# A change to a kernel

A Trainium2 kernel in raw Bass. Each change is traced through the code before it is run; then its result is given, and at the end why.

## The inputs

From the reference program:

~~~python
D_MODEL = 1024
BATCH = 1
SEQ = 512
DEPTH = 2
CHUNK = 64
HEAD_DIM = 64
NORM_EPS = 1e-6
D_FF = 2816
A_HEADS = 4
A_LEFT_CHUNKS = 8
A_REL_PAST = 128
A_REL_SIZE = CHUNK + A_REL_PAST
B_HEADS = 4
B_CONV = 4
C_Q_HEADS = 8
C_KV_HEADS = 2
C_WINDOW = 128
C_WINDOW_CHUNKS = C_WINDOW // CHUNK
ROPE_THETA = 10000.0
N_BRANCH = 3
N_ADA = 9
A_W = A_HEADS * HEAD_DIM
B_W = B_HEADS * HEAD_DIM
C_QW = C_Q_HEADS * HEAD_DIM
C_KVW = C_KV_HEADS * HEAD_DIM
IN_SIZES = (A_W, A_W, A_W, 3 * B_W, B_W, B_HEADS, B_HEADS, C_QW, C_KVW, C_KVW, N_BRANCH * D_MODEL)
IN_TOTAL = 3 * A_W + 4 * B_W + 2 * B_HEADS + C_QW + 2 * C_KVW + N_BRANCH * D_MODEL
F32 = jnp.float32
kernel_name = 'hybrid_chunk_causal_encoder_block'
_drawn_inputs = setup_inputs
def setup_inputs(seed: int = 0) -> dict:
    key = jax.random.key(seed)
    ks = jax.random.split(key, 24)
    def nrm(k, shape, scale):
        return jax.random.normal(k, shape, jnp.float32) * scale
    def gain(k, shape):
        return 1.0 + 0.05 * jax.random.normal(k, shape, jnp.float32)
    dt = jnp.exp(jax.random.uniform(ks[12], (DEPTH, B_HEADS), jnp.float32, math.log(1e-3), math.log(1e-1)))
    return {
        'x': nrm(ks[0], (BATCH, SEQ, D_MODEL), 1.0),
        'c': nrm(ks[1], (BATCH, D_MODEL), 1.0),
        'ada_w': nrm(ks[2], (DEPTH, D_MODEL, N_ADA * D_MODEL), 0.5 * D_MODEL ** -0.5),
        'ada_b': nrm(ks[3], (DEPTH, N_ADA * D_MODEL), 0.1),
        'ffn1_norm_g': gain(ks[4], (DEPTH, D_MODEL)),
        'ffn1_w_in': nrm(ks[5], (DEPTH, D_MODEL, 2 * D_FF), D_MODEL ** -0.5),
        'ffn1_w_out': nrm(ks[6], (DEPTH, D_FF, D_MODEL), D_FF ** -0.5),
        'mix_norm_g': gain(ks[7], (DEPTH, D_MODEL)),
        'mix_w_in': nrm(ks[8], (DEPTH, D_MODEL, IN_TOTAL), D_MODEL ** -0.5),
        'a_rel_bias': nrm(ks[9], (DEPTH, A_HEADS, A_REL_SIZE), 0.5),
        'b_conv_w': nrm(ks[10], (DEPTH, B_CONV, 3 * B_W), B_CONV ** -0.5),
        'b_a_log': jnp.log(jax.random.uniform(ks[11], (DEPTH, B_HEADS), jnp.float32, 1.0, 16.0)),
        'b_dt_bias': dt + jnp.log(-jnp.expm1(-dt)),
        'b_norm_g': gain(ks[13], (DEPTH, HEAD_DIM)),
        'c_sinks': nrm(ks[14], (DEPTH, C_Q_HEADS), 1.0),
        'w_up_a': nrm(ks[15], (DEPTH, A_W, D_MODEL), A_W ** -0.5),
        'w_up_b': nrm(ks[16], (DEPTH, B_W, D_MODEL), B_W ** -0.5),
        'w_up_c': nrm(ks[17], (DEPTH, C_QW, D_MODEL), C_QW ** -0.5),
        'mix_w_out': nrm(ks[18], (DEPTH, D_MODEL, D_MODEL), D_MODEL ** -0.5),
        'ffn2_norm_g': gain(ks[19], (DEPTH, D_MODEL)),
        'ffn2_w_in': nrm(ks[20], (DEPTH, D_MODEL, 2 * D_FF), D_MODEL ** -0.5),
        'ffn2_w_out': nrm(ks[21], (DEPTH, D_FF, D_MODEL), D_FF ** -0.5),
        'final_norm_g': gain(ks[22], (D_MODEL,)),
    }
def setup_inputs(seed=0):
    import zlib
    import numpy as np
    out = dict(_drawn_inputs(seed))
    spreads = {}
    factors = {'ffn1_norm_g': 5.019,
     'mix_norm_g': 3.318,
     'a_rel_bias': 3.478,
     'b_norm_g': 6.765,
     'c_sinks': 46.651,
     'ffn2_norm_g': 5.062}
    for name, (base, spread) in spreads.items():
        noise = np.random.default_rng([zlib.crc32(name.encode()), seed]).standard_normal(out[name].shape)
        drawn = base * np.exp(spread * noise) if base else spread * noise
        out[name] = jnp.asarray(drawn.astype(out[name].dtype))
    for name, factor in factors.items():
        out[name] = (out[name] * factor).astype(out[name].dtype)
    return out
~~~

## The kernel

This version passes the check below. Parts that the changes do not touch are left out, as marked.

~~~python
from contextlib import ExitStack
import numpy as np
import concourse.bass as bass
from concourse import mybir
F32 = mybir.dt.float32
F32R = mybir.dt.float32r
ALU = mybir.AluOpType
ACT = mybir.ActivationFunctionType
AX = mybir.AxisListType
P = 128
D_MODEL, SEQ, DEPTH = 1024, 512, 2
CHUNK, HEAD = 64, 64
D_FF = 2816
EPS = 1e-6
KD = D_MODEL // P
TT = SEQ // P
NCH = SEQ // CHUNK
F_HALF = (12, 10)
KMAX = max(F_HALF)
ADA_FIRST, ADA_LAYER, ADA_MAIN = 16, 72, 56
# ... lines 21 to 26 stand in the diff
U_UP, U_OUT = MIX + M_IN, MIX + M_IN + 8
NEG = -1e30
assert 2 * (sum(F_HALF) * P) == 2 * D_FF and U_OUT + 8 == 2 * SUB
HEAD_OF_SLOT = (0, 2, 1, 3)
# ... lines 31 to 39 left out
    def __init__(self, sem, per_layer, credit=0):
        self.sem, self.per_layer, self.credit = sem, per_layer, credit
    def at(self, layer, n):
        return layer * self.per_layer + (n + self.credit)
def encoder_kernel(nc, a, out):
    ctx = ExitStack()
    with ctx:
        base = [16512]
        def place(name, shape, dt, at=None):
            size = 4 * int(np.prod(shape[1:]))
            size = (size + 31) // 32 * 32
            off = base[0] if at is None else at
            if at is None:
                base[0] += size
            return nc.alloc_sbuf_tensor_at(name, shape, dt, offset=off)
        A0 = base[0]
        base[0] += 65536
        x = place("x", [P, KD, SEQ], F32)
        uh = place("uh", [P, KD, SEQ], F32R)
        ul = place("ul", [P, KD, SEQ], F32R)
        RAW0 = base[0]
        raw = place("raw", [P, RAW, KMAX * P], F32)
        WH0 = base[0]
        wh = place("wh", [P, 2, KMAX * P], F32R)
        wl = place("wl", [P, 2, KMAX * P], F32R)
        ada_raw = place("ada_raw", [P, 2, KD * P], F32)
        ada_sum = place("ada_sum", [P, 6 * 24], F32)
        mod = place("mod", [P, 16], F32)
        gate_sum = place("gate_sum", [P, KD], F32)
        cond = place("cond", [P, KD * P], F32)
        ada_b = place("ada_b", [P, 6 * 24], F32)
        norm_g = place("norm_g", [P, 6, KD], F32)
# ... lines 72 to 77 stand in the diff
        eps = place("eps", [P, 2], F32)
        tri = place("tri", [P, P], F32)
        same_chunk = place("same_chunk", [P, P], F32)
        tri_c = place("tri_c", [P, CHUNK], F32)
        later_c = place("later_c", [P, CHUNK], F32)
        ident_c = place("ident_c", [P, CHUNK], F32)
        level_mask = place("level_mask", [P, LEVELS, CHUNK], F32)
        rot = place("rot", [P, P], F32)
        cos = place("cos", [P, SEQ], F32)
# ... lines 87 to 102 left out
        warm = place("warm", [P, 2], F32)
# ... lines 104 to 106 left out
        first_t = [gate_hold[:, :], ssq[:, :], sq[:, 0, :], sq[:, 1, :]]
        h32 = place("h32", [P, 2, SEQ], F32, A0 + 57344)
        silu_s = place("silu_s", [P, 2, SEQ], F32, A0 + 61440)
# ... lines 110 to 116 stand in the diff
        bp = place("bp", [P, 8, SEQ], F32, W0)
        intra = place("intra", [P, TT, 4, CHUNK], F32, W0 + 16384)
        k_beta = place("k_beta", [P, 2, 4, HEAD], F32, W0 + 20480)
        u_val = place("u_val", [P, TT, 4, HEAD], F32, W0 + 24576)
        wT = place("wT", [P, 2, SEQ], F32, A0)
        k_dec = place("k_dec", [P, TT, 4, HEAD], F32, A0 + 8192)
        st = place("st", [P, NCH + 1, 2, HEAD], F32, A0 + 12288)
        v_beta = place("v_beta", [P, 2, 4, HEAD], F32, A0 + 17408)
        Tm = place("Tm", [P, 8, CHUNK], F32, A0 + 26624)
        Um = place("Um", [P, 8, CHUNK], F32, A0 + 28672)
        Ym = place("Ym", [P, 8, CHUNK], F32, A0 + 30720)
        cT = place("cT", [P, 8, CHUNK], F32, A0 + 20480)
        eg = place("eg", [P, 2, 2, P], F32, A0 + 22528)
# ... lines 130 to 133 left out
        xn = [place(f"xn{d}", [P, SEQ], F32, tails[d]) for d in range(KD)]
        lT = [place("lT0", [P, 8, CHUNK], F32, A0 + 24576), place("lT1", [P, 8, CHUNK], F32, tails[6])]
        dcy = place("dcy", [P, 8, CHUNK], F32, tails[7])
# ... lines 137 to 141 left out
        PS = ctx.enter_context(nc.psum_tensor("PS", [P, 8, SEQ], F32))
        gates_dram = nc.dram_tensor("gates_dram", (24, P, SEQ), F32, kind="Internal").ap()
        def sig(name, per_layer=0, credit=0):
            return Signal(ctx.enter_context(nc.semaphore(name)), per_layer, credit)
        arrived = [sig(f"arrived{j}", 16 * UNITS // RAW) for j in range(RAW)]
        hi_ready = sig("hi_ready", UNITS, RAW)
        lo_ready = sig("lo_ready", UNITS, RAW)
        unit_done = sig("unit_done", UNITS, 2)
        consts_in = sig("consts_in")
        tables_in = sig("tables_in")
        cond_in = sig("cond_in")
        cond_done = sig("cond_done")
        layer_in = sig("layer_in", 16 * 5)
# ... lines 155 to 160 stand in the diff
        mod_done = sig("mod_done", 3)
        gate_sum_done = sig("gate_sum_done", 3)
        gate_mods_done = sig("gate_mods_done", 3)
# ... lines 164 to 166 left out
        rstd_mm = sig("rstd_mm", 3)
# ... lines 168 to 170 left out
        uh_done = sig("uh_done", 24)
        ul_done = sig("ul_done", 24)
# ... lines 173 to 256 left out
        out_done = [sig(f"out_done{j}") for j in range(2)]
        block = ctx.enter_context(nc.Block())
        def out_index(l, sub, half, d):
# ... lines 260 to 274 stand in the diff
                e.wait_ge(lo_ready.sem, n)
                e.dma_start(raw[:, j, 0:K * P], src).then_inc(arrived[j].sem, 16)
            for l in range(DEPTH):
                def ffn(first, name):
                    m0 = first // RAW
                    for half, F in enumerate(F_HALF):
                        start = l == 0 and first == 0 and half == 0
                        if start:
# ... lines 283 to 292 stand in the diff
                        m0 += F // 2
                        with e.Fori(0, 2) as i:
                            for j in range(4):
# ... lines 296 to 304 left out
                with e.Fori(0, 11) as i:
                    for j in range(4):
                        load(l, MIX // RAW + i, j, a["mix_in"][l * 44 + 4 * i + j], KD)
                with e.Fori(0, 2) as i:
                    for j in range(4):
                        load(l, U_UP // RAW + i, j, a["mix_up"][l * 8 + 4 * i + j], KD)
                with e.Fori(0, 2) as i:
                    for j in range(4):
                        load(l, U_OUT // RAW + i, j, a["mix_out"][l * 8 + 4 * i + j], KD)
                ffn(2 * SUB, "ffn2")
            for d in range(KD):
                e.wait_ge(out_ready.sem, d + 1)
                e.dma_start(out[:, d, :], x[:, d, :]).then_inc(out_done[d % 2].sem, 16)
            for j in range(2):
# ... lines 319 to 328 stand in the diff
            def load_unit(l, i, j, u):
                e.wait_ge(ada_step.sem, l * ADA_LAYER + 2 * i + (j + ADA_FIRST - 1))
                e.dma_start(ada_raw[:, j, :], a["ada_w"][u]).then_inc(ada_in[j].sem, 16)
            for l in range(DEPTH):
                with e.Fori(0, ADA_MAIN // 2) as i:
                    for j in range(2):
                        load_unit(l, i, j, l * ADA_LAYER + 2 * i + (ADA_FIRST + j))
                with e.Fori(ADA_MAIN // 2, ADA_LAYER // 2) as i:
                    for j in range(2):
# ... lines 338 to 344 stand in the diff
                    e.wait_ge(lo_ready.sem, n + (1 + RAW))
                for k in ks:
                    if waits is not None:
                        waits(k)
                    for w, v in ((wh, xh), (wh, xl), (wl, xh)):
                        mm = e.matmul(PS[:, bank, :], w[:, j % 2, k * P:(k + 1) * P], v[:, k, :],
# ... lines 351 to 364 stand in the diff
                e.sem_inc(settled.sem, 1)
            def norm(l, s):
                e.wait_ge(ssq_done.sem, ssq_done.at(l, 6 * (s + 1)))
                for t in range(TT):
                    e.matmul(PS[:, 6, t:t + 1], ssq[:, t * P:(t + 1) * P], ones_mean[:, 0:1],
                             start=t == 0, stop=False)
                e.wait_ge(sq_done.sem, sq_done.at(l, 8 * (s + 1)))
                for t in range(TT):
# ... lines 373 to 383 stand in the diff
                for half, F in enumerate(F_HALF):
                    def in_unit(i, j):
                        n = l * UNITS + 4 * i + (n0 + j)
                        f = l * 44 + 2 * i + (base_f + F_HALF[0] * half + j // 2)
                        e.wait_ge((h_done if j % 2 else silu_done).sem, f + 1)
# ... lines 389 to 396 stand in the diff
                        for j in range(4):
                            in_unit(i, j)
                    n0 += 2 * F
                    fs = base_f + (F_HALF[0] if half == 0 else 22)
                    with e.Fori(0, 2) as i:
                        for j in range(4):
                            n = l * UNITS + 4 * i + (n0 + j)
# ... lines 404 to 408 left out
                    n0 += 8
            def mixing(l):
                def proj(m):
                    e.wait_ge(in_done.sem, l * 44 + (m + 1))
                    unit(l, l * UNITS + (MIX + m), m, KD, m % 4, uh, ul)
                at_quarter = [0]
                def gates(quarters):
                    for _ in range(quarters):
                        g, part = divmod(at_quarter[0], 4)
                        at_quarter[0] += 1
                        m = gate_unit(g)
                        if part == 0:
# ... lines 421 to 424 left out
                        unit(l, l * UNITS + (MIX + m), m, KD, gate_bank(g), uh, ul,
                             ks=range(2 * part, 2 * part + 2))
                def proj_a(i, ks=range(KD)):
                    if ks[0] == 0:
# ... lines 429 to 435 stand in the diff
                for k in range(KD):
                    for v, w in ((uh, ab_hi), (ul, ab_hi), (uh, ab_lo)):
                        mm = e.matmul(PS[0:8, 6, :], w[:, k, :], v[:, k, :],
                                      start=(k == 0 and v is uh and w is ab_hi), stop=(k == KD - 1 and w is ab_lo))
                mm.then_inc(ab_mm.sem, 1)
# ... lines 441 to 447 stand in the diff
                        mm.then_inc(ab_tr.sem, 1)
                    e.wait_ge(l2_sq.sem, l2_sq.at(l, i + 1))
                    if i >= 2:
# ... lines 451 to 463 left out
                def run_decay(q):
                    if q:
                        e.wait_ge(tok_done.sem, tok_done.at(l, 2 * q))
                    for r in halves:
                        e.matmul(PS[r, 4 if q else 5, :], later_c[r, :],
                                 ident_c[r, :].unsqueeze(1).broadcast_to([64, 8, CHUNK]), start=True, stop=False,
                                 skip_group_check=True)
                    for ts in range(8):
                        t, s = 2 * q + ts // 4, ts % 4
                        for r in halves:
                            mm = e.matmul(PS[r, 4 if q else 5, ts * CHUNK:(ts + 1) * CHUNK],
                                          sc[r, 4 * t + s:4 * t + s + 1].broadcast_to([64, CHUNK]), tri_c[r, :],
# ... lines 476 to 522 left out
                def rotate(i):
                    if i in (1, 3):
                        e.wait_ge(rope_done.sem, rope_done.at(l, i))
                    e.matmul(PS[:, 2 + i // 4, :], rot[:, :], ct[i][:, :], start=True, stop=True).then_inc(rot_mm.sem, 1)
# ... lines 527 to 693 left out
                for t in range(TT):
# ... lines 695 to 702 left out
                    for kt in range(t + 1):
                        e.wait_ge(pt_done.sem, pt_done.at(l, n_pt + max(kt - 1, 0)))
                        for h in range(4):
                            sh = sco[:, 2 * h:2 * h + 2, :].rearrange("p a n -> p (a n)")
                            mm = e.transpose(PS[:, 4 + kt % 2, h * P:(h + 1) * P], sh[:, kt * P:(kt + 1) * P], ident[:, :])
# ... lines 708 to 711 left out
                    for two in range(2):
                        for kt in range(t + 1):
                            for h in (2 * two, 2 * two + 1):
                                r = slice(64 * (h % 2), 64 * (h % 2) + 64)
                                mm = e.matmul(PS[r, 6, two * P:(two + 1) * P], v_tok[:, kt, h * HEAD:(h + 1) * HEAD],
                                              pT[:, kt, h * P:(h + 1) * P], start=(kt == 0), stop=(kt == t))
# ... lines 718 to 721 left out
                for d in range(KD):
                    n = l * UNITS + (U_UP + d)
                    e.wait_ge(mg_used.sem, l * 8 + (d + 1))
                    e.wait_ge(lo_ready.sem, n + (1 + RAW))
                    for b, ks in enumerate((range(0, 2), range(2, 4), range(4, 8))):
                        for k in ks:
                            for w, v in ((wh, oh), (wh, ol), (wl, oh)):
                                mm = e.matmul(PS[:, 3 * (d % 2) + b, :], w[:, d % 2, k * P:(k + 1) * P], v[:, k, :],
                                              start=(k == ks[0] and w is wh and v is oh),
                                              stop=(k == ks[-1] and w is wl))
                    mm.then_inc(unit_done.sem, 1)
                with e.Fori(0, 2) as i:
                    for j in range(4):
                        n = l * UNITS + 4 * i + (U_OUT + j)
                        e.wait_ge(x_done.sem, l * 40 + 4 * i + (out_index(l, 1, 0, j) + 1))
# ... lines 737 to 742 stand in the diff
                norm(l, 1)
                mixing(l)
                norm(l, 2)
                ffn(l, 2, 2 * SUB)
            norm(DEPTH, 0)
        def steps(e, l, first, count, K, nxt, split, use, but_last=False):
            bodies, m0 = count // 4, first // 4
            def body(i, last):
                for j in range(4):
                    if last and but_last and j == 3:
                        pass
                    elif j < 2:
                        split(l, m0, i, j + 2, K)
                    elif not last:
                        split(l, m0 + 1, i, j - 2, K)
                    elif nxt is not None:
                        split(l, m0 + 1, i, j - 2, nxt)
# ... lines 760 to 767 left out
        def _(e):
            def split(l, m0, i, j, K):
                e.wait_ge(arrived[j].sem, l * (16 * UNITS // RAW) + 16 * i + 16 * (m0 + 1))
                e.wait_ge(unit_done.sem, l * UNITS + 4 * i + (4 * m0 + j + 1))
                e.activation(wh[:, j % 2, 0:K * P], raw[:, j, 0:K * P], ACT.Copy).then_inc(hi_ready.sem, 1)
            def multiplied(l, n, i=0):
                e.wait_ge(unit_done.sem, l * UNITS + 4 * i + (n + 3))
# ... lines 775 to 782 left out
            def root(l, s):
                e.wait_ge(norm_mm.sem, norm_mm.at(l, s + 1))
                e.activation(root_tok[:, :], PS[:, 6, 0:TT], ACT.Sqrt, bias=eps[:, 0:1]).then_inc(root_done.sem, 1)
            def norm(l, s, n):
# ... lines 787 to 789 left out
                for k in range(KD):
                    e.wait_ge(t_done.sem, t_done.at(l, 8 * s + k + 1))
                    e.activation(uh[:, k, :], t_buf[:, k % 4, :], ACT.Identity, bias=mod[:, k:k + 1])\
                        .then_inc(uh_done.sem, 1)
            def ffn(l, s, first, last):
                base_f = 22 * (s // 2)
                for half, F in enumerate(F_HALF):
                    f0 = base_f + F_HALF[0] * half
                    def use_in(i, j):
                        multiplied(l, first + j, i)
                        f = l * 44 + 2 * i + (f0 + j // 2)
                        if j % 2 == 0:
                            e.wait_ge(h_done.sem, f + 1)
                            e.activation(silu_s[:, j // 2, :], PS[:, j // 2, :], ACT.Silu).then_inc(silu_done.sem, 1)
# ... lines 804 to 818 left out
            def mixing(l):
# ... lines 820 to 844 left out
                def ab_nonlinear():
# ... lines 846 to 851 left out
                    e.activation(sc[:, 112:128], sc[:, 96:112], ACT.Ln, bias=eps[:, 1:2]).then_inc(ab_a.sem, 1)
# ... lines 853 to 855 left out
                for m in range(14):
# ... lines 857 to 859 left out
                    if 1 <= m <= 6:
                        e.wait_ge(conv_done.sem, conv_done.at(l, m))
                        e.activation(bp[:, m - 1, :], t_buf[:, (m - 1) % 2, :], ACT.Silu).then_inc(conv_silu.sem, 1)
# ... lines 863 to 919 left out
                for i in range(2):
                    e.activation(bp[:, 6 + i, :], bp[:, 6 + i, :], ACT.Silu).then_inc(on_silu.sem, 1)
# ... lines 922 to 924 left out
                def probs_T(n, banks, dst):
                    e.wait_ge(pt_mm.sem, pt_mm.at(l, n + 1))
                    e.activation(dst, banks, ACT.Copy).then_inc(pt_done.sem, 1)
                n = 0
                for t in range(TT):
                    lo = 0 if t else P
                    e.wait_ge(negmax_done.sem, negmax_done.at(l, t + 1))
                    for h in range(8):
                        e.activation(sco[:, h, lo:256], sco[:, h, lo:256], ACT.Exp, bias=mx[:, 16 + h:17 + h],
                                     accum_out=mx[:, 32 + h:33 + h])
# ... lines 935 to 969 left out
                for t in range(TT):
                    w = (t + 1) * P
                    e.wait_ge(negmax_done.sem, negmax_done.at(l, 4 + t + 1))
                    for h in range(4):
                        sh = sco[:, 2 * h:2 * h + 2, :].rearrange("p a n -> p (a n)")
                        last = e.activation(sh[:, 0:w], sh[:, 0:w], ACT.Exp, bias=mx[:, 16 + h:17 + h],
                                            accum_out=mx[:, 32 + h:33 + h])
# ... lines 977 to 981 left out
                    for kt in range(t + 1):
                        probs_T(n, PS[:, 4 + kt % 2, :], pT[:, kt, :])
# ... lines 984 to 996 left out
                for d in range(KD):
# ... lines 998 to 1004 left out
                    e.activation(uh[:, d, :], up_m[:, 3 + d % 2, :], ACT.Copy).then_inc(mh_done.sem, 1)
                for d in range(KD):
                    if d < KD - 1:
                        ahead(U_OUT + d)
                    if d == 1:
# ... lines 1010 to 1022 stand in the diff
                e.activation(mod[:, k:k + 1], ada_sum[:, k:k + 1], ACT.Identity, bias=ada_b[:, k:k + 1])\
                    .then_inc(first_mods.sem, 1)
                e.wait_ge(mod_done.sem, 1)
                e.activation(scale_eff[:, k:k + 1], ada_sum[:, KD + k:KD + k + 1], ACT.Identity,
                             scale=norm_g[:, 0, k:k + 1], bias=scale_0[:, k:k + 1]).then_inc(first_mods.sem, 1)
                e.wait_ge(first_mods.sem, 2 * k + 2)
                e.wait_ge(xn_done.sem, k + 1)
                if k >= 4:
                    e.wait_ge(ul_done.sem, k - 3)
                e.activation(uh[:, k, :], xn[k][:, :], ACT.Identity, scale=scale_eff[:, k:k + 1], bias=mod[:, k:k + 1])\
# ... lines 1033 to 1045 stand in the diff
                ffn(l, 0, 0, False)
                norm(l, 1, SUB)
                mixing(l)
                norm(l, 2, 2 * SUB)
# ... lines 1050 to 1052 left out
        def _(e):
            TTo, TS, STT = e.tensor_tensor, e.tensor_scalar, e.scalar_tensor_tensor
            def split(l, m0, i, j, K):
                e.wait_ge(hi_ready.sem, l * UNITS + 4 * i + (4 * m0 + j + 1 + RAW))
                TTo(wl[:, j % 2, 0:K * P], raw[:, j, 0:K * P], wh[:, j % 2, 0:K * P], ALU.subtract)\
                    .then_inc(lo_ready.sem, 1)
            def multiplied(l, n, i=0):
                e.wait_ge(unit_done.sem, l * UNITS + 4 * i + (n + 3))
# ... lines 1061 to 1070 left out
            def norm(l, s, n):
                e.wait_ge(ada_step.sem, ada_step.at(l, (0, 32, 56)[s]))
                q, v = bass.ds(l * 3 + s, 1), bass.ds(l * 72 + 24 * s, 16)
                TTo(mod[:, :], ada_sum[:, v], ada_b[:, v], ALU.add).then_inc(mod_done.sem, 1)
                e.wait_ge(mod_done.sem, mod_done.at(l, s + 1))
                STT(out=scale_eff[:, :], in0=mod[:, 8:16], scalar=1.0,
                    in1=norm_g[:, q, :].rearrange("p a n -> p (a n)"), op0=ALU.add, op1=ALU.mult)\
# ... lines 1078 to 1083 left out
                e.wait_ge(rstd_mm.sem, rstd_mm.at(l, s + 1))
                def scaled(k):
                    if k >= 4:
                        e.wait_ge(ul_done.sem, ul_done.at(l, 8 * s + k - 3))
                    STT(out=t_buf[:, k % 4, :], in0=x[:, k, :], scalar=scale_eff[:, k:k + 1], in1=PS[:, 6, :],
                        op0=ALU.mult, op1=ALU.mult).then_inc(t_done.sem, 1)
                scaled(0)
                scaled(1)
                for k in range(KD):
                    e.wait_ge(uh_done.sem, uh_done.at(l, 8 * s + k + 1))
                    STT(out=ul[:, k, :], in0=t_buf[:, k % 4, :], scalar=mod[:, k:k + 1], in1=uh[:, k, :],
                        op0=ALU.add, op1=ALU.subtract).then_inc(ul_done.sem, 1)
                    if k + 2 < KD:
                        scaled(k + 2)
            def ada_unit(l, pair, j, u):
                e.wait_ge(ada_in[j].sem, l * (16 * ADA_LAYER // 2) + 16 * pair + 16)
                STT(out=ada_raw[:, j, :], in0=ada_raw[:, j, :], scalar=1.0, in1=cond[:, :], op0=ALU.mult, op1=ALU.mult,
                    accum_out=ada_sum[:, bass.ds(u, 1)]).then_inc(ada_step.sem, 1)
# ... lines 1102 to 1105 left out
            def gate_mods(l, s):
                e.wait_ge(ada_step.sem, ada_step.at(l, (8, 32, 56)[s]))
                v = bass.ds(l * 72 + (24 * s + 16), KD)
                TTo(gate_sum[:, :], ada_sum[:, v], ada_b[:, v], ALU.add).then_inc(gate_sum_done.sem, 1)
# ... lines 1110 to 1113 left out
            def residual(l, s, half, d, bank):
                STT(out=x[:, d, :], in0=PS[:, bank, :], scalar=gate_eff[:, d:d + 1], in1=x[:, d, :],
                    op0=ALU.mult, op1=ALU.add).then_inc(x_done.sem, 1)
            def ffn(l, s, first, last):
                base_f = 22 * (s // 2)
                for half, F in enumerate(F_HALF):
                    f0 = base_f + F_HALF[0] * half
                    def use_in(i, j):
# ... lines 1122 to 1126 left out
                        TTo(h32[:, j // 2, :], silu_s[:, j // 2, :], PS[:, 2 + j // 2, :], ALU.mult)\
# ... lines 1128 to 1135 left out
                        elif half == 0:
                            ada_next(l, i + ADA_MAIN // 2, j // 2)
                    steps(e, l, first, 2 * F, KD, F, split, use_in)
                    first += 2 * F
                    if half == 0:
                        gate_mods(l, s)
                    def use_out(i, j):
                        multiplied(l, first + j, i)
# ... lines 1144 to 1148 left out
                        elif s == 2 and half == 0 and j % 2:
                            ada_next(l, i + (ADA_MAIN // 2 + 6), j // 2)
                    steps(e, l, first, 8, F, KD if half == 0 or not last else None, split, use_out, half == 1)
                    first += 8
            def mixing(l):
                def ahead(n):
                    split(l, (n + 2) // 4, 0, (n + 2) % 4, KD)
                def ab_decay():
                    e.wait_ge(ab_a.sem, ab_a.at(l, 4))
                    STT(out=sc[:, 192:208], in0=sc[:, 64:80], scalar=0.0, in1=sc[:, 112:128], op0=ALU.max, op1=ALU.add)\
                        .then_inc(ab_v.sem, 1)
                    e.wait_ge(ab_v.sem, ab_v.at(l, 3))
                    STT(out=by_t(0), in0=by_t(192), scalar=-1.0,
# ... lines 1162 to 1168 stand in the diff
                    if m >= 10:
                        i = m - 10
                        e.wait_ge(l2_root.sem, l2_root.at(l, i + 1))
                        e.reciprocal(h32[:, i % 2, :], h32[:, i % 2, :]).then_inc(l2_inv.sem, 1)
                        e.wait_ge(l2_inv.sem, l2_inv.at(l, i + 1))
                        STT(out=bp[:, i, :], in0=bp[:, i, :], scalar=HEAD ** -0.5 if i < 2 else 1.0,
                            in1=h32[:, i % 2, :], op0=ALU.mult, op1=ALU.mult).then_inc(qk_done.sem, 1)
# ... lines 1176 to 1181 left out
                    ahead(MIX + m)
                    if m < 6:
# ... lines 1184 to 1187 left out
                        TS(y, v, conv_w[:, m, 3:4], None, ALU.mult).then_inc(conv_step.sem, 1)
                        for back in (1, 2, 3):
                            e.wait_ge(conv_step.sem, conv_step.at(l, 3 * m + back))
                            STT(out=y[:, back:], in0=v[:, :SEQ - back], scalar=conv_w[:, m, 3 - back:4 - back],
                                in1=y[:, back:], op0=ALU.mult, op1=ALU.add)\
                                .then_inc((conv_step if back < 3 else conv_done).sem, 1)
                    if m == 6:
                        TTo(a_bias[:, :, :], a_bias[:, :, :], a_mask[:, :].unsqueeze(1).broadcast_to([P, 4, 2 * P]),
# ... lines 1196 to 1199 left out
                    if m == 9:
# ... lines 1201 to 1203 left out
                        TTo(by_t(64), sc[:, 32:64].rearrange("p (t s) -> p t s", t=TT)[:, :, 0:4],
                            small[:, 0:4].unsqueeze(1).broadcast_to([P, TT, 4]), ALU.add).then_inc(ab_v.sem, 1)
                gate_mods(l, 1)
                e.wait_ge(ab_a.sem, ab_a.at(l, 7))
                TTo(sc[:, 192:208], sc[:, 16:32], sc[:, 176:192], ALU.mult).then_inc(ab_v.sem, 1)
# ... lines 1209 to 1215 left out
                def differences(q):
                    e.wait_ge(gcb_mm.sem, gcb_mm.at(l, q + 1))
                    TTo(lT[q][:, :, :], ps8(4 if q else 5), sc[:, 128 + 8 * q:136 + 8 * q].unsqueeze(2)
                        .broadcast_to([P, 8, CHUNK]), ALU.subtract).then_inc(diff_done.sem, 1)
# ... lines 1220 to 1229 left out
                def lower(q):
# ... lines 1231 to 1233 left out
                    TTo(lT[q][:, :, :], lT[q][:, :, :], ps8(4 if q else 6), ALU.mult).then_inc(lt_done.sem, 1)
                def decayed_q(q):
# ... lines 1236 to 1239 left out
                    TTo(v, v, eg[:, :, :, :], ALU.mult).then_inc(qe_done.sem, 1)
# ... lines 1241 to 1248 left out
                def rope(i):
                    e.wait_ge(rot_mm.sem, rot_mm.at(l, i + 1))
                    TTo(sq[:, i % 2, :], PS[:, 2 + i // 4, :], sin[:, :], ALU.mult).then_inc(rot_step.sem, 1)
                    TTo(ct[i][:, :], ct[i][:, :], cos[:, :], ALU.mult).then_inc(rot_step.sem, 1)
# ... lines 1253 to 1258 left out
                for q in range(PAIRS):
                    e.wait_ge(lt_done.sem, lt_done.at(l, q + 1))
                    def blocks(lv):
# ... lines 1262 to 1266 left out
                        TTo(cT[:, :, :], lT[q][:, :, :], by_s(level_mask[:, lv, :]), ALU.mult).then_inc(ct_done.sem, 1)
# ... lines 1268 to 1271 left out
                    TTo(Um[:, :, :], by_s(ident_c[:, :]), cT[:, :, :], ALU.subtract).then_inc(u_done.sem, 1)
                    for lv in range(LEVELS):
                        g = LEVELS * q + lv
                        if lv == 0:
                            e.wait_ge(y_mm.sem, y_mm.at(l, g + 1))
                            TTo(Tm[:, :, :], by_s(ident_c[:, :]), ps8(7), ALU.subtract).then_inc(tm_done.sem, 1)
# ... lines 1278 to 1321 left out
                def normalised(i):
# ... lines 1323 to 1325 left out
                    STT(out=bp[:, 4 + i, :], in0=bp[:, 4 + i, :], scalar=small[:, 8:9], in1=h32[:, i, :],
                        op0=ALU.mult, op1=ALU.mult).then_inc(on_step.sem, 1)
                    e.wait_ge(on_step.sem, on_step.at(l, 3 * i + 2))
                    e.wait_ge(on_silu.sem, on_silu.at(l, i + 1))
                    TTo(bp[:, 4 + i, :], bp[:, 4 + i, :], bp[:, 6 + i, :], ALU.mult).then_inc(on_step.sem, 1)
# ... lines 1331 to 1333 left out
                def scaled_scores_c(t):
# ... lines 1335 to 1338 left out
                    STT(out=sco[:, :, lo:256], in0=PS[:, 0:4, :].rearrange("p b (c n) -> p (b c) n", c=2)[:, :, lo:256],
                        scalar=HEAD ** -0.5, in1=c_mask[:, :].unsqueeze(1).broadcast_to([P, 8, 2 * P])[:, :, lo:256],
                        op0=ALU.mult, op1=ALU.add).then_inc(bias_done.sem, 1)
# ... lines 1342 to 1346 left out
                    TS(mx[:, 16:24], mx[:, 8:16], -1.0, None, ALU.mult).then_inc(negmax_done.sem, 1)
# ... lines 1348 to 1379 left out
                def scaled_scores_a(t):
# ... lines 1381 to 1386 left out
                    STT(out=sA[:, :, near:w], in0=PS[:, 0:4, near:w], scalar=HEAD ** -0.5,
                        in1=a_bias[:, :, 256 - (w - near):256], op0=ALU.mult, op1=ALU.add).then_inc(bias_done.sem, 1)
# ... lines 1389 to 1391 left out
                    TS(mx[:, 16:20], mx[:, 0:4], -1.0, None, ALU.mult).then_inc(negmax_done.sem, 1)
# ... lines 1393 to 1412 left out
                def merged_lo(d):
                    e.wait_ge(mh_done.sem, mh_done.at(l, d + 1))
                    TTo(ul[:, d, :], up_m[:, 3 + d % 2, :], uh[:, d, :], ALU.subtract).then_inc(ml_done.sem, 1)
                for d in range(KD):
# ... lines 1417 to 1421 left out
                    for b in range(3):
                        last = TTo(up_m[:, b, :], g_in[d % 2][b][:, :], PS[:, 3 * (d % 2) + b, :], ALU.mult)
# ... lines 1424 to 1441 left out
            for s in (lo_ready, unit_done, silu_done, h_done, x_done, in_done, mg_used):
                e.sem_inc(s.sem, s.credit)
            for d in range(KD):
                add_square(0, -1, d)
            e.wait_ge(consts_in.sem, 16 * 6)
# ... lines 1447 to 1472 stand in the diff
                ffn(l, 0, 0, False)
                norm(l, 1, SUB)
                mixing(l)
# ... lines 1476 to 1478 left out
            e.wait_ge(rstd_mm.sem, 3 * DEPTH + 1)
            for d in range(KD):
                STT(out=x[:, d, :], in0=x[:, d, :], scalar=final_g[:, d:d + 1], in1=PS[:, 6, :],
                    op0=ALU.mult, op1=ALU.mult).then_inc(out_ready.sem, 1)
def _units(w, cols):
    L, K, _ = w.shape
    w = w[:, :, cols].reshape(L, K // P, P, len(cols) // P, P)
    return np.ascontiguousarray(w.transpose(0, 3, 2, 1, 4)).reshape(-1, P, K // P * P)
def _cols(v):
    v = v.reshape(v.shape[:-1] + (v.shape[-1] // P, P))
    return np.ascontiguousarray(np.moveaxis(v, -1, 0))
def _layout(i):
    f32 = np.float32
    L = DEPTH
    i = {k: np.asarray(v) for k, v in i.items()}
# ... lines 1494 to 1499 stand in the diff
    o["final_g"] = _cols(i["final_norm_g"])
    F = D_FF // P
    pairs = np.stack([np.arange(D_FF).reshape(F, P), D_FF + np.arange(D_FF).reshape(F, P)], 1).reshape(-1)
    for n in ("ffn1", "ffn2"):
        o[n + "_in"] = _units(i[n + "_w_in"], pairs)
        cut = F_HALF[0] * P
        o[n + "_out0"] = _units(i[n + "_w_out"][:, :cut], np.arange(D_MODEL))
        o[n + "_out1"] = _units(i[n + "_w_out"][:, cut:], np.arange(D_MODEL))
    AQ, AK, AV, BQ, BZ, BA, BB, CQ, CK, CV, G = np.cumsum([0, 256, 256, 256, 768, 256, 4, 4, 512, 128, 128])
    r = np.arange
    cq = np.concatenate([CQ + 64 * h + r(64) for j in range(4) for h in (j, j + 4)])
    cols = np.concatenate([BQ + r(768), BZ + r(256), cq, CK + r(128), CV + r(128), G + r(2176),
                           AQ + r(256), AK + r(256), AV + r(256), G + 2176 + r(896)])
    o["mix_in"] = _units(i["mix_w_in"], cols)
    slot = np.array(HEAD_OF_SLOT)
    ab = i["mix_w_in"][:, :, np.concatenate([BA + slot, BB + slot])]
    o["w_ab"] = np.ascontiguousarray(ab.reshape(L, KD, P, 8).transpose(0, 2, 1, 3))
    up_c = i["w_up_c"][:, np.concatenate([64 * h + r(64) for j in range(4) for h in (j, j + 4)])]
    o["mix_up"] = _units(np.concatenate([i["w_up_a"], i["w_up_b"], up_c], 1), r(D_MODEL))
    o["mix_out"] = _units(i["mix_w_out"], r(D_MODEL))
    p, j = r(P)[:, None], r(2 * P)[None, :]
    rel = np.clip(P + p - j, -(CHUNK - 1), 128) + CHUNK - 1
    o["a_bias"] = np.ascontiguousarray(i["a_rel_bias"][:, :, rel].transpose(0, 2, 1, 3))
    o["a_far"] = np.ascontiguousarray(np.broadcast_to(i["a_rel_bias"][:, None, :, -1], (L, P, 4)))
    o["conv_w"] = np.ascontiguousarray(i["b_conv_w"].reshape(L, 4, 6, P).transpose(0, 3, 2, 1))
    small = np.zeros((L, P, 32), f32)
# ... lines 1526 to 1532 left out
    same = q // CHUNK == c // CHUNK
# ... lines 1534 to 1542 left out
    rot = np.zeros((P, P), f32)
# ... lines 1544 to 1550 left out
    o["cos"] = np.tile(np.cos(ang).astype(f32), (4, 1))
# ... lines 1552 to 1569 left out
~~~

## The check

Each version is built for the chip and then run in the instruction-level simulator with its race detector on. The run must end, and the outputs must be finite and agree with the reference within bounds. A version can fail by a data race, a semaphore race, a deadlock, NaN or inf, wrong values, a read of memory that it has not written, or a refusal by the build. The simulator fills memory that was never written with NaN and refuses most reads of bytes that still belong to an earlier tile.

## Change 1, to the kernel above

~~~diff
--- before.py
+++ after.py
@@ -21,6 +21,8 @@
 ADA_LOTS = KD
 RAW = 4
 UNITS = 180
+LAG = 3
+WAKE = 24
 SUB = 60
 MIX = SUB
 M_C, M_A, M_IN = 8, 31, 44
@@ -72,6 +74,7 @@
         final_g = place("final_g", [P, KD], F32)
         scale_eff = place("scale_eff", [P, KD], F32)
         scale_0 = place("scale_0", [P, KD], F32)
+        cond_k = place("cond_k", [P, KD], F32)
         gate_eff = place("gate_eff", [P, KD], F32)
         ident = place("ident", [P, P], F32)
         ones_mean = place("ones_mean", [P, P], F32)
@@ -110,7 +113,7 @@
         hh = place("hh", [P, KMAX, SEQ], F32R, A0)
         hl = place("hl", [P, KMAX, SEQ], F32R, A0 + KMAX * 2048)
         t_buf = place("t_buf", [P, 4, SEQ], F32, A0 + 49152)
-        ada0 = place("ada0", [P, 16, KD * P], F32, A0)
+        ada0 = place("ada0", [P, ADA_LOTS, KD, 2, P], F32, A0)
         oh = place("oh", [P, KD, SEQ], F32R, A0)
         ol = place("ol", [P, KD, SEQ], F32R, A0 + 16384)
         W0 = A0 + 32768
@@ -155,6 +158,9 @@
         x_in = [sig(f"x_in{j}") for j in range(KD // 2)]
         xn_done = sig("xn_done")
         first_mods = sig("first_mods")
+        cond_k_in = sig("cond_k_in")
+        mean_in = sig("mean_in")
+        ada0_mm = sig("ada0_mm")
         ada0_in = [sig(f"ada0_in{j}") for j in range(ADA_LOTS)]
         ada_in = [sig(f"ada_in{j}") for j in range(2)]
         ada_step = sig("ada_step", ADA_LAYER, ADA_FIRST)
@@ -260,15 +266,16 @@
             return (0, 16, 24)[sub] + (8 * half if sub != 1 else 0) + d
         @block.sync
         def _(e):
-            e.dma_start(cond[:, :], a["c"].broadcast_to([P, KD * P])).then_inc(cond_in.sem, 16)
-            def ada_lot(lot):
-                for v in (lot, KD + lot):
-                    e.dma_start(ada0[:, v, :], a["ada_w"][v]).then_inc(ada0_in[lot].sem, 16)
-            for t, src in ((ones_mean, "ones_mean"), (eps, "eps"), (ident, "ident"), (final_g, "final_g"), (ada_b, "ada_b")):
+            e.dma_start(ones_mean[:, :], a["ones_mean"]).then_inc(mean_in.sem, 16)
+            for j in range(KD // 2):
+                e.dma_start(x[:, 2 * j:2 * j + 2, :], a["x"][:, 2 * j:2 * j + 2, :]).then_inc(x_in[j].sem, 16)
+            e.dma_start(cond_k[:, :], a["c_k"]).then_inc(cond_k_in.sem, 16)
+            e.dma_start(ident_c[:, :], a["ident_c"]).then_inc(consts_in.sem, 16)
+            for t, src in ((eps, "eps"), (ident, "ident"), (ada_b, "ada_b"), (final_g, "final_g")):
                 e.dma_start(t[:, :], a[src]).then_inc(consts_in.sem, 16)
             e.dma_start(norm_g[:, :, :], a["norm_g"]).then_inc(consts_in.sem, 16)
-            for j in range(KD // 2):
-                e.dma_start(x[:, 2 * j:2 * j + 2, :], a["x"][:, 2 * j:2 * j + 2, :]).then_inc(x_in[j].sem, 16)
+            def ada_lot(lot):
+                e.dma_start(ada0[:, lot, :, :, :], a["ada_first"][lot]).then_inc(ada0_in[lot].sem, 16)
             def load(l, m, j, src, K):
                 n = l * UNITS + (4 * m + j + 1)
                 e.wait_ge(hi_ready.sem, n)
@@ -283,10 +290,11 @@
                             for j in range(4):
                                 if j < 2:
                                     ada_lot(j)
-                                else:
-                                    for lot in range(3 * j - 4, 3 * j - 1):
+                                elif j == 2:
+                                    for lot in range(2, ADA_LOTS):
                                         ada_lot(lot)
                                 load(0, 0, j, a[name + "_in"][j], KD)
+                            e.dma_start(cond[:, :], a["c"].broadcast_to([P, KD * P])).then_inc(cond_in.sem, 16)
                         with e.Fori(1 if start else 0, F // 2) as i:
                             for j in range(4):
                                 load(l, m0 + i, j, a[name + "_in"][l * 44 + F_HALF[0] * 2 * half + 4 * i + j], KD)
@@ -319,10 +327,9 @@
                 e.wait_ge(out_done[j].sem, 16 * KD // 2)
         @block.gpsimd
         def _(e):
-            for lot in range(ADA_LOTS):
-                e.wait_ge(ada0_in[lot].sem, 32)
+            e.wait_ge(arrived[3].sem, 16)
             for t, src in ((tri, "tri"), (same_chunk, "same_chunk"), (tri_c, "tri_c"), (later_c, "later_c"),
-                           (ident_c, "ident_c"), (rot, "rot"), (cos, "cos"),
+                           (rot, "rot"), (cos, "cos"),
                            (sin, "sin"), (c_mask, "c_mask"), (a_mask, "a_mask")):
                 e.dma_start(t[:, :], a[src]).then_inc(tables_in.sem, 16)
             e.dma_start(level_mask[:, :, :], a["level_mask"]).then_inc(tables_in.sem, 16)
@@ -338,7 +345,6 @@
                         load_unit(l, i, j, l * -ADA_LAYER + 2 * i + (ADA_LAYER - ADA_MAIN + j))
         @block.tensor
         def _(e):
-            e.wait_ge(consts_in.sem, 16 * 6)
             def unit(l, n, j, K, bank, xh, xl, waits=None, ks=None):
                 ks = range(K) if ks is None else ks
                 if ks[0] == 0:
@@ -351,14 +357,31 @@
                                       start=(k == 0 and w is wh and v is xh), stop=(k == K - 1 and w is wl))
                 if ks[-1] == K - 1:
                     mm.then_inc(unit_done.sem, 1)
-            def first_pair(l, n, banks, there):
-                e.wait_ge(lo_ready.sem, n + (2 + RAW))
-                for k in range(KD):
-                    there(k)
-                    for j in range(2):
-                        for w, v in ((wh, uh), (wh, ul), (wl, uh)):
+            def first_sums(k):
+                e.wait_ge(ada0_in[k].sem, 16)
+                if k >= 2:
+                    e.wait_ge(ada_step.sem, 2 * (k - 1))
+                for kt in range(KD):
+                    for h in range(2):
+                        mm = e.matmul(PS[64 * h:64 * h + 64, 4 + k % 2, 0:P], cond_k[:, kt:kt + 1].broadcast_to([P, 64]),
+                                      ada0[:, k, kt, h, :], start=(kt == 0), stop=(kt == KD - 1))
+                mm.then_inc(ada0_mm.sem, 1)
+            def first_pair(l, n, banks, s):
+                for step in range(KD + LAG):
+                    if (l, s) == (0, 0) and 1 <= step < KD - 1:
+                        first_sums(step + 1)
+                    for j, k in ((0, step), (1, step - LAG)):
+                        if not 0 <= k < KD:
+                            continue
+                        if k == 0:
+                            e.wait_ge(lo_ready.sem, n + (j + 1 + RAW))
+                        if j == 0:
+                            e.wait_ge(uh_done.sem, uh_done.at(l, 8 * s + k + 1))
+                        for w, v in ((wh, uh), (wl, uh), (wh, ul)):
+                            if j == 0 and v is ul:
+                                e.wait_ge(ul_done.sem, ul_done.at(l, 8 * s + k + 1))
                             mm = e.matmul(PS[:, banks[j], :], w[:, j, k * P:(k + 1) * P], v[:, k, :],
-                                          start=(k == 0 and w is wh and v is uh), stop=(k == KD - 1 and w is wl))
+                                          start=(k == 0 and w is wh and v is uh), stop=(k == KD - 1 and v is ul))
                         if k == KD - 1:
                             mm.then_inc(unit_done.sem, 1)
             def settle():
@@ -373,11 +396,16 @@
                     mm = e.matmul(PS[:, 6, t:t + 1], sq[:, 1, t * P:(t + 1) * P], ones_mean[:, 0:1],
                                   start=False, stop=t == TT - 1)
                 mm.then_inc(norm_mm.sem, 1)
+                if (l, s) == (0, 0):
+                    e.wait_ge(cond_done.sem, 1)
+                    first_sums(0)
                 e.wait_ge(rstd_done.sem, rstd_done.at(l, s + 1))
                 for t in range(TT):
                     mm = e.matmul(PS[:, 6, t * P:(t + 1) * P], rstd_tok[:, t:t + 1].broadcast_to([P, P]), ident[:, :],
                                   start=True, stop=True)
                 mm.then_inc(rstd_mm.sem, 1)
+                if (l, s) == (0, 0):
+                    first_sums(1)
             def ffn(l, s, first):
                 base_f = 22 * (s // 2)
                 n0 = first
@@ -389,8 +417,7 @@
                         unit(l, n, j, KD, (0, 2, 1, 3)[j], uh, ul)
                     if half == 0:
                         e.wait_ge(h_done.sem, h_done.at(l, base_f - 1))
-                        first_pair(l, l * UNITS + n0, (0, 2),
-                                   lambda k: e.wait_ge(ul_done.sem, ul_done.at(l, 8 * s + k + 1)))
+                        first_pair(l, l * UNITS + n0, (0, 2), s)
                         in_unit(0, 2)
                         in_unit(0, 3)
                     with e.Fori(1 - half, F // 2) as i:
@@ -429,7 +456,7 @@
                         e.wait_ge(in_done.sem, in_done.at(l, M_A + i))
                     unit(l, l * UNITS + (MIX + M_A + i), M_A + i, KD, 7, uh, ul, ks=ks)
                 e.wait_ge(in_done.sem, l * 44 + 2)
-                first_pair(l, l * UNITS + MIX, (0, 1), lambda k: e.wait_ge(ul_done.sem, ul_done.at(l, 8 + k + 1)))
+                first_pair(l, l * UNITS + MIX, (0, 1), 1)
                 for m in range(2, 9):
                     proj(m)
                 e.wait_ge(ab_lo_done.sem, ab_lo_done.at(l, 1))
@@ -441,7 +468,7 @@
                 for i in range(4):
                     proj(9 + i)
                     if i == 0:
-                        e.wait_ge(tables_in.sem, 16 * 11)
+                        e.wait_ge(tables_in.sem, 16 * 10)
                         e.wait_ge(ab_copied.sem, ab_copied.at(l, 1))
                         for t in range(TT):
                             mm = e.transpose(PS[:, 6, 8 * t:8 * t + 8], ab_T[:, t * P:(t + 1) * P], ident[0:8, 0:8])
@@ -737,6 +764,10 @@
                         def m_there(k):
                             e.wait_ge(ml_done.sem, ml_done.at(l, k + 1))
                         unit(l, n, j, KD, 6 + j % 2, uh, ul, m_there if j == 0 else None)
+            e.wait_ge(mean_in.sem, 16)
+            for _ in range(WAKE):
+                e.matmul(PS[:, 3, 0:P], ones_mean[:, :], ones_mean[:, :], start=True, stop=True)
+            e.wait_ge(consts_in.sem, 16 * 6)
             for l in range(DEPTH):
                 norm(l, 0)
                 ffn(l, 0, 0)
@@ -1010,13 +1041,14 @@
                         e.activation(warm[:, 0:1], eps[:, 0:1], ACT.Sqrt)
                     e.wait_ge(x_done.sem, x_done.at(l, out_index(l, 1, 0, d) + 1))
                     square(l, 1, d)
-            e.wait_ge(cond_in.sem, 16)
-            e.activation(cond[:, :], cond[:, :], ACT.Silu).then_inc(cond_done.sem, 1)
             e.sem_inc(hi_ready.sem, RAW)
+            e.wait_ge(cond_k_in.sem, 16)
+            e.activation(cond_k[:, :], cond_k[:, :], ACT.Silu).then_inc(cond_done.sem, 1)
             for d in range(KD):
                 e.wait_ge(x_in[d // 2].sem, 16)
                 square(0, -1, d)
             e.wait_ge(consts_in.sem, 16 * 6)
+            e.activation(warm[:, 0:1], eps[:, 0:1], ACT.Sqrt)
             root(0, 0)
             def first_row(k):
                 e.wait_ge(ada_step.sem, 2 * k + 2)
@@ -1033,13 +1065,14 @@
                     .then_inc(uh_done.sem, 1)
                 e.activation(first_t[k % 4], xn[k][:, :], ACT.Identity, scale=scale_eff[:, k:k + 1],
                              bias=mod[:, k:k + 1]).then_inc(t_done.sem, 1)
+            split(0, 0, 0, 0, KD)
             first_row(0)
-            split(0, 0, 0, 0, KD)
-            first_row(1)
             split(0, 0, 0, 1, KD)
-            for k in range(2, KD):
+            for k in range(1, KD):
                 first_row(k)
             e.sem_inc(mods_done.sem, 1)
+            e.wait_ge(cond_in.sem, 16)
+            e.activation(cond[:, :], cond[:, :], ACT.Silu).then_inc(cond_done.sem, 1)
             for l in range(DEPTH):
                 if l:
                     norm(l, 0, 0)
@@ -1162,7 +1195,7 @@
                         in1=sc[:, 224:228].unsqueeze(1).broadcast_to([P, TT, 4]), op0=ALU.mult, op1=ALU.mult)\
                         .then_inc(ab_v.sem, 1)
                 e.wait_ge(ab_hi_done.sem, ab_hi_done.at(l, 1))
-                e.wait_ge(tables_in.sem, 16 * 11)
+                e.wait_ge(tables_in.sem, 16 * 10)
                 TTo(ab_lo[:, :, :], ab_raw[:, :, :], ab_hi[:, :, :], ALU.subtract).then_inc(ab_lo_done.sem, 1)
                 by_t = lambda c: sc[:, c:c + 16].rearrange("p (t s) -> p t s", t=TT)
                 for m in range(14):
@@ -1447,26 +1480,32 @@
             STT(out=scale_0[:, :], in0=ada_b[:, KD:2 * KD], scalar=1.0, in1=norm_g[:, 0, :], op0=ALU.add, op1=ALU.mult)\
                 .then_inc(mod_done.sem, 1)
             inverse_root(0, 0)
-            e.wait_ge(rstd_mm.sem, 1)
-            for d in range(KD):
-                TTo(xn[d][:, :], x[:, d, :], PS[:, 6, :], ALU.mult).then_inc(xn_done.sem, 1)
-            e.wait_ge(cond_done.sem, 1)
-            def first_lot(k):
-                e.wait_ge(ada0_in[k].sem, 32)
-                for v in (k, KD + k):
-                    STT(out=ada0[:, v, :], in0=ada0[:, v, :], scalar=1.0, in1=cond[:, :], op0=ALU.mult,
-                        op1=ALU.mult, accum_out=ada_sum[:, v:v + 1]).then_inc(ada_step.sem, 1)
+            def first_sums(k):
+                e.wait_ge(ada0_mm.sem, k + 1)
+                for part in range(2):
+                    v = KD * part + k
+                    STT(out=ada0[:, k, 0, part, 0:CHUNK], in0=PS[:, 4 + k % 2, part * CHUNK:(part + 1) * CHUNK], scalar=1.0,
+                        in1=ident_c[:, :], op0=ALU.mult, op1=ALU.mult, accum_out=ada_sum[:, v:v + 1])\
+                        .then_inc(ada_step.sem, 1)
+            def normed(k):
+                TTo(xn[k][:, :], x[:, k, :], PS[:, 6, :], ALU.mult).then_inc(xn_done.sem, 1)
             def first_lo(k):
                 e.wait_ge(uh_done.sem, k + 1)
                 e.wait_ge(t_done.sem, k + 1)
                 TTo(ul[:, k, :], first_t[k % 4], uh[:, k, :], ALU.subtract).then_inc(ul_done.sem, 1)
-            first_lot(0)
+            split(0, 0, 0, 0, KD)
+            e.wait_ge(rstd_mm.sem, 1)
+            first_sums(0)
+            normed(0)
+            split(0, 0, 0, 1, KD)
+            normed(1)
             for k in range(1, KD):
-                first_lot(k)
+                first_sums(k)
                 first_lo(k - 1)
-                if k <= 2:
-                    split(0, 0, 0, k - 1, KD)
+                if k + 1 < KD:
+                    normed(k + 1)
             first_lo(KD - 1)
+            e.wait_ge(cond_done.sem, 2)
             for l in range(DEPTH):
                 if l:
                     norm(l, 0, 0)
@@ -1494,6 +1533,9 @@
     o = {}
     o["x"] = _cols(i["x"].reshape(SEQ, D_MODEL)).transpose(0, 2, 1)
     o["c"] = i["c"].reshape(1, D_MODEL)
+    first = i["ada_w"][0, :, 0:2 * D_MODEL].reshape(KD, P, 2, KD, 2, CHUNK)
+    o["ada_first"] = np.ascontiguousarray(first.transpose(3, 1, 0, 4, 2, 5)).reshape(KD, P, KD, 2, P)
+    o["c_k"] = _cols(i["c"].reshape(D_MODEL))
     o["ada_w"] = np.ascontiguousarray(i["ada_w"].transpose(0, 2, 1)).reshape(-1, P, D_MODEL)
     o["ada_b"] = _cols(i["ada_b"].reshape(6 * 3 * D_MODEL))
     o["norm_g"] = _cols(np.stack([i["ffn1_norm_g"], i["mix_norm_g"], i["ffn2_norm_g"]], 1).reshape(6, D_MODEL))
~~~

### Trace

1. The diff in order.
- Constants `LAG = 3`, `WAKE = 24`.
- A new 32-byte `cond_k`; `ada0` reshaped to `[P, ADA_LOTS, KD, 2, P]` at A0.
- New semaphores `cond_k_in`, `mean_in`, `ada0_mm`.
- Sync queue: `ones_mean` on its own semaphore, `x` earlier, `ident_c` moved in from the Pool queue, one DMA per lot, `cond` later.
- Pool queue: a wait on `arrived[3]` replaces the lot waits, and one table leaves.
- PE: `first_sums` (banks 4 and 5), a lagged `first_pair`, split waits, warm-up matmuls into bank 3, `tables_in` 11 to 10.
- ACT: Silu of `cond_k`, splits reordered, Silu of `cond` last.
- DVE: diagonal sums from PSUM, interleaved with `normed`, `split` and `first_lo`.
- Layout: `ada_first`, `c_k`.

2. Sizes. `ada0` holds 8·8·2·128·4 = 65536 bytes, exactly the A0 reservation and the old 16·1024·4. A lot is 8192 bytes, so lot 7 spans A0+57344 to A0+65536, where `h32` and `silu_s` also lie. `cond_k` adds 32 bytes.

3. DMA counts. `consts_in` carried ones_mean, eps, ident, final_g, ada_b and norm_g: 6. It now carries ident_c, eps, ident, ada_b, final_g and norm_g: again 6, so `16 * 6` is the full count. The Pool list was 10 names plus `level_mask` = 11; it is now 9 plus 1 = 10, matching both edited waits. `ada0_in[k]` gets one DMA, and 16 is awaited. The Trainium skill's DMA page says only the full count means that all data landed, and every wait here is for a full total.

4. Who covers the moved constants? `ident_c` is read by PE and by DVE's `first_sums`; both wait `consts_in` 96 first. `ones_mean` is read by the warm-up and by `norm` on PE after `e.wait_ge(mean_in.sem, 16)`. `cond_k` is read by PE after `cond_done >= 1`, which ACT raises after its Silu; ACT waits `cond_k_in` before that. The later `cond` Silu raises `cond_done` to 2, and DVE waits 2 before the first `ada_unit` can read `cond`. These covers hold.

5. Is the new sum the right number? `first` reshapes to (kt, p, part, lot, h, c), and the transpose (3,1,0,4,2,5) gives (lot, p, kt, h, part, c). `c_k[p, kt]` is c[128kt+p]. The matmul with the broadcast column puts in each of the partitions 64h..64h+63 the row of sums over columns (part, c). Multiplying 64 columns by `ident_c` and accumulating leaves, on partition 64h+c, output column 1024·part+128·lot+64h+c. That is the `ada_sum` column `KD * part + k`, as `first_row` reads it, provided `ident_c` holds a 64-wide identity on each half; its use by `Um` and `Tm` fits that, though its layout line is left out.

6. Accumulation groups. For each kt, h = 0 writes partitions 0–63 and h = 1 writes 64–127, each with `start=(kt == 0)` in one bank. Could the second start clear the first half's bits? The skill's PSUM page limits the clear to the quadrants written, and these are different quadrants. Closed. In `first_pair`, banks 0 and 2 start on (k 0, wh, uh) and stop on the last `ul` product, which is now the last of the order.

7. Sync queue startup. The first four loads wait for n = 1..4 on `hi_ready` and `lo_ready`, whose credits of 4 come from ACT and DVE. ACT's credit is now its first instruction, and DVE's stands before its `consts_in` wait. So lots, units 0–3 and `cond` all issue.

8. Cross-engine startup by hand, looking for a cycle.
- PE: `norm_mm`, then `first_sums(0)` (cond_done 1, lot 0), then `rstd_done`.
- ACT: root, then split 0 (arrived[0], unit_done 1 under credit 2), then `first_row(0)`.
- DVE: `inverse_root`, then split 0 (hi_ready 5, from ACT), then `rstd_mm` 1, `first_sums(0)` giving ada_step 2, and `normed(0)`.
- ACT `first_row(0)`: ada_step 2, mod_done 1, xn_done 1, then uh_done 1; then split 1 raises hi_ready to 6, which DVE awaits.
- DVE k = 1: ada0_mm 2, which PE raised right after `rstd_mm`; `first_lo(0)`; `normed(2)`.

No cycle so far.

9. Middle and last trips. PE step 0 needs lo_ready 5, uh_done 1 and ul_done 1, all produced above. Step 1 issues `first_sums(2)` (ada_step 2) before waiting ul_done 2; DVE needs ada0_mm 3 before `first_lo(1)`, so the order fits. Step 3 starts j = 1, k = 0 with lo_ready 6, already raised. Step 4 issues `first_sums(5)` (ada_step 8, from lots 0–3). Step 6 issues `first_sums(7)` (ada_step 12), then waits ul_done 7, which DVE makes after that sum. Step 7 has no sum, waits 8 and finishes j = 0. Step 10 finishes j = 1. Sums cover k = 0..7 exactly once.

10. Do PE and DVE meet in a bank? For k ≥ 2 the wait `2 * (k - 1)` means that both parts of lot k−2, the previous reader of that bank, have finished; lot k−1 uses the other bank. The last DVE reads of banks 5 and 6 are lot 7's sums and `normed(7)`. ACT's `first_row(7)` waits ada_step 16 and xn_done 8, then raises uh_done 8, which PE waits before later bank reuse. Ordered. Bank 3's warm-up output has no reader, and its later unit restarts it on the same engine.

11. Reuse of A0. DVE overwrites `ada0[:, k, 0, part, 0:CHUNK]` only after `ada0_mm` k+1, so PE's read is over. ACT's first `silu_s` write comes after a `unit_done`, which PE reaches after all lot reads; the skill states that matmuls complete in program order. DVE's own lot-7 scratch lies under `h32`, and the chain ada_step 16 → uh_done 8 → unit_done → silu precedes that overwrite. `first_t[k % 4]` is reused only after ul_done k−3, and first after norm's PE reads of `ssq` and `sq`, through `rstd_mm` and `xn_done`.

12. Other users of `first_pair`: s = 1 and 2, and s = 0 in layer 1, wait `uh_done` and `ul_done` at 8s+k+1, matching `norm`. j = 1 trails by three k, so its operands were already awaited. The per-unit `lo_ready` waits guard each weight slot, and unit_done still rises unit 0 before unit 1.

13. The Pool queue's `arrived[3] >= 16`: the second load on that semaphore needs hi_ready 8, after the first arrived, so only one DMA can meet it. `xn` sits in `tails`, whose lines are left out; `normed` writes the same full tiles as before, after the same `rstd_mm`. New operands are fp32 with a broadcast stationary like `rstd_tok`'s; DVE takes one PSUM input.

14. Weighing: no fault is found. The riskiest access is PE's rewrite of banks 4 and 5 against DVE's diagonal reads, closed by `e.wait_ge(ada_step.sem, 2 * (k - 1))`. The residual doubt is in left-out lines. The forecast is a pass.

Verdict before the run: it passes the check (chance of passing: 87 in 100).

### Result

The version passed the check.

## Why change 1 passed

A near version failed with a data race:

~~~text
RaceCondition: Single-core race (core 0)
WRITE(picked_66) without proper synchronization with prior op WRITE(picked_66) which is DVE instruction #10, but this WRITE is only synchronized with DVE instructions through #8.
[cut]
~~~

From that version to this one:

~~~diff
--- before.py
+++ after.py
@@ -76,5 +76,4 @@
         scale_0 = place("scale_0", [P, KD], F32)
         cond_k = place("cond_k", [P, KD], F32)
-        picked = place("picked", [P, CHUNK], F32)
         gate_eff = place("gate_eff", [P, KD], F32)
         ident = place("ident", [P, P], F32)
@@ -1486,5 +1485,5 @@
                 for part in range(2):
                     v = KD * part + k
-                    STT(out=picked[:, :], in0=PS[:, 4 + k % 2, part * CHUNK:(part + 1) * CHUNK], scalar=1.0,
+                    STT(out=ada0[:, k, 0, part, 0:CHUNK], in0=PS[:, 4 + k % 2, part * CHUNK:(part + 1) * CHUNK], scalar=1.0,
                         in1=ident_c[:, :], op0=ALU.mult, op1=ALU.mult, accum_out=ada_sum[:, v:v + 1])\
                         .then_inc(ada_step.sem, 1)
~~~

The easiest place to break is the main output of DVE's `first_sums`, which nothing needs: only `accum_out` matters. In the near version all sixteen `STT` instructions wrote one tile, `picked`, and no wait of DVE covered the write of a lot's first part before that of its second: none stands between the two parts of a lot. The simulator refused it: "WRITE(picked_66) without proper synchronization with prior op WRITE(picked_66) which is DVE instruction #10, but this WRITE is only synchronized with DVE instructions through #8". The pair is two DVE writes of the same bytes; likely they are consecutive `STT`s, whose numbers the cut message does not fully give.

Here the output is `ada0[:, k, 0, part, 0:CHUNK]`, a different slice for each `k` and `part`, so no two of these writes meet. Each slice was last read by PE's matmuls of lot `k`, and `e.wait_ge(ada0_mm.sem, k + 1)` covers both parts, since `mm.then_inc(ada0_mm.sem, 1)` sits on the last matmul of the lot and the PSUM page says matmuls complete in program order. The lot's DMA is covered through PE's `ada0_in[k]` wait.

The rule that decides, from the message, is that program order on DVE does not order two writes of the same bytes. Whether the chip would be harmed was not run; only a discarded value was overwritten.

The trace in hindsight. The forecast was right. Step 11 decided it in part: it closes DVE's write against PE's reads with `ada0_mm`. It never asks whether DVE's sixteen discarded outputs overlap one another, which is where the near version failed; the distinct `k` and `part` indices close that. Recounted: 65536 bytes, six `consts_in` DMAs, ten table DMAs, and sums for lots 0 to 7 once each agree with the code. Steps 5 and 13 rested partly on left-out lines, the layout of `ident_c` and the place of `tails`; the pass settles both for the simulator.

To carry over. When an instruction is kept only for its accumulator, check its discarded main output as a real write: repeated writes to one scratch tile on the same engine need between them a wait that covers the earlier write or an explicit drain, or distinct bytes.
